# A change to a kernel

A Trainium2 kernel in raw Bass. Each change is traced through the code before it is run; then its result is given, and at the end why.

## The inputs

From the reference program:

~~~python
D_MODEL = 1024
BATCH = 1
SEQ = 256
DEPTH = 2
MEM_LEN = 256
EPS = 1e-6
N_A = DEPTH // 2
N_B = DEPTH - N_A
SSM_EXPAND = 2
D_INNER = SSM_EXPAND * D_MODEL
SSM_HEADDIM = 64
SSM_HEADS = D_INNER // SSM_HEADDIM
SSM_GROUPS = 4
SSM_HPG = SSM_HEADS // SSM_GROUPS
D_STATE = 128
D_CONV = 4
SSD_CHUNK = 256
CONV_DIM = D_INNER + 2 * SSM_GROUPS * D_STATE
IN_PROJ_DIM = D_INNER + CONV_DIM + SSM_HEADS
ATT_HEADS = 16
ATT_HEADDIM = D_MODEL // ATT_HEADS
MOBA_BLOCK = 256
MOBA_TOPK = 3
Q_CHUNK = 64
REL_BUCKETS = 32
REL_MAX_DIST = 128
MEM_HEADS = 4
MEM_HEADDIM = D_MODEL // MEM_HEADS
D_FF = -(-8 * D_MODEL // (3 * 256)) * 256
SEQ_ALIGN = 256
kernel_name = 'yoco_ssd_moba_hybrid'
_drawn_inputs = setup_inputs
def setup_inputs(seed: int = 0) -> dict:
    key = jax.random.key(seed)
    ks = jax.random.split(key, 32)
    f32 = jnp.float32
    D = D_MODEL
    def nrm(k, shape, fan_in):
        return jax.random.normal(k, shape, f32) * (fan_in ** -0.5)
    def gain(k, shape):
        return 1.0 + 0.05 * jax.random.normal(k, shape, f32)
    dt0 = jnp.exp(jax.random.uniform(ks[7], (N_A, SSM_HEADS), f32)
                  * (math.log(0.1) - math.log(0.001)) + math.log(0.001))
    dt0 = jnp.maximum(dt0, 1e-4)
    return {
        'x': jax.random.normal(ks[0], (BATCH, SEQ, D), f32),
        'mem': jax.random.normal(ks[1], (BATCH, MEM_LEN, D), f32),
        'mix_pre_g': gain(ks[2], (DEPTH, D)),
        'mix_post_g': gain(ks[3], (DEPTH, D)),
        'ssm_w_in': nrm(ks[4], (N_A, D, IN_PROJ_DIM), D),
        'ssm_conv_w': nrm(ks[5], (N_A, D_CONV, CONV_DIM), D_CONV),
        'ssm_conv_b': 0.01 * jax.random.normal(ks[6], (N_A, CONV_DIM), f32),
        'ssm_dt_bias': dt0 + jnp.log(-jnp.expm1(-dt0)),
        'ssm_a_log': jnp.log(jax.random.uniform(ks[8], (N_A, SSM_HEADS), f32, 1.0, 16.0)),
        'ssm_d': gain(ks[9], (N_A, SSM_HEADS)),
        'ssm_norm_g': gain(ks[10], (N_A, D_INNER)),
        'ssm_w_out': nrm(ks[11], (N_A, D_INNER, D), D_INNER),
        'kv_norm_g': gain(ks[12], (D,)),
        'w_kv': nrm(ks[13], (D, 2 * D), D),
        'moba_w_q': nrm(ks[14], (N_B, D, D), D),
        'moba_w_o': nrm(ks[15], (N_B, D, D), D),
        'rel_bias': 0.5 * jax.random.normal(ks[16], (REL_BUCKETS, ATT_HEADS), f32),
        'mem_norm_g': gain(ks[17], (D,)),
        'mem_pre_g': gain(ks[18], (DEPTH, D)),
        'mem_post_g': gain(ks[19], (DEPTH, D)),
        'mem_w_q': nrm(ks[20], (DEPTH, D, D), D),
        'mem_w_kv': nrm(ks[21], (DEPTH, D, 2 * D), D),
        'mem_w_o': nrm(ks[22], (DEPTH, D, D), D),
        'ffn_pre_g': gain(ks[23], (DEPTH, D)),
        'ffn_post_g': gain(ks[24], (DEPTH, D)),
        'ffn_w_gu': nrm(ks[25], (DEPTH, D, 2 * D_FF), D),
        'ffn_w_down': nrm(ks[26], (DEPTH, D_FF, D), D_FF),
    }
def setup_inputs(seed=0):
    import zlib
    import numpy as np
    out = dict(_drawn_inputs(seed))
    spreads = {}
    factors = {'ssm_conv_b': 4.614}
    for name, (base, spread) in spreads.items():
        noise = np.random.default_rng([zlib.crc32(name.encode()), seed]).standard_normal(out[name].shape)
        drawn = base * np.exp(spread * noise) if base else spread * noise
        out[name] = jnp.asarray(drawn.astype(out[name].dtype))
    for name, factor in factors.items():
        out[name] = (out[name] * factor).astype(out[name].dtype)
    return out
~~~

## The kernel

This version passes the check below. Parts that the changes do not touch are left out, as marked.

~~~python
import math
from contextlib import ExitStack
import concourse.bass as bass
from concourse import mybir
F32, F32R, BF16 = mybir.dt.float32, mybir.dt.float32r, mybir.dt.bfloat16
ALU = mybir.AluOpType
ACT = mybir.ActivationFunctionType
AX = mybir.AxisListType
P = 128
D = 1024
S = 256
ST = S // P
KD = D // P
EPS = 1e-6
DI = 2 * D
SSM_HEADS, SSM_GROUPS, NSTATE, HD = 32, 4, 128, 64
XT = DI // P
CONV = DI + 2 * SSM_GROUPS * NSTATE
CT = CONV // P
GT = XT // SSM_GROUPS
TAPS = 4
DFF = 2816
FT = DFF // P
AH = 16
MH = 4
BUCKETS, MAX_DIST = 32, 128
SLOTS = 4
UNIT = 2048
TC = UNIT // KD
MR = UNIT // D
NEG = -1e30
G_ROW, D_ROW = 32, 64
CAUS = P + S
C_ID, C_TRI, C_CAUS, C_HOT, C_END = 0, P, P + S, 2 * P + S, 2 * P + 2 * S
ORDER = [
    ("xbc", "T", CONV // TC), ("z", "T", DI // TC),
    ("k0", "T", 4), ("v0", "V", 4),
    ("w_out", "M", DI // P // MR),
    ("q0", "T", 4), ("wo0", "M", 4),
    ("gu0", "T", 2 * DFF // TC), ("down0", "M", FT // MR),
    ("mq", "T", 4), ("mk", "T", 4), ("mv", "V", 4), ("mo", "M", 4),
    ("k1", "T", 4), ("v1", "V", 4),
    ("q1", "T", 4), ("wo1", "M", 4),
    ("gu1", "T", 2 * DFF // TC), ("down1", "M", FT // MR),
]
PIECES = [
    ("xbc", 0, 12), ("z", 0, 8), ("k0", 0, 4), ("v0", 0, 2), ("w_out", 0, 8), ("v0", 2, 2),
    ("q0", 0, 4), ("wo0", 0, 4), ("k1", 0, 2), ("gu0", 0, 22), ("down0", 0, 11), ("k1", 2, 2),
    ("mq", 0, 4), ("v1", 0, 1), ("mk", 0, 4), ("mv", 0, 4), ("v1", 1, 1), ("mo", 0, 4), ("v1", 2, 2),
    ("q1", 0, 4), ("wo1", 0, 4), ("gu1", 0, 22), ("down1", 0, 11),
]
SSD_FILLS = {1: ("k0", 0, 0), 3: ("k0", 0, 1), 4: ("k0", 1, 0), 6: ("k0", 1, 1), 7: ("k0", 2, 0), 9: ("k0", 2, 1),
             10: ("k0", 3, 0), 12: ("k0", 3, 1), 13: ("v0", 0, 0), 15: ("v0", 0, 1), 16: ("v0", 1, 0), 17: ("v0", 1, 1)}
KIND = {name: kind for name, kind, _ in ORDER}
U = {}
NAME_OF = []
for _name, _first, _count in PIECES:
    for _i in range(_first, _first + _count):
        U[(_name, _i)] = len(NAME_OF)
        NAME_OF.append((_name, _i))
NUNITS = len(NAME_OF)
def freed_by(name, i):
    if name == "params" or name == "xbc":
        return "dve"
    if name in ("gu0", "gu1"):
        return "dve" if i % 2 else "act"
    return "act"
BANKED = [("params", 0), ("dt", 0)] + [n for n in NAME_OF if KIND[n[0]] != "M"]
V_OF = {n: v for v, n in enumerate(BANKED)}
FREED = []
# ... lines 71 to 75 left out
def reversed_last(ap):
    dims = [list(d) for d in ap.ap]
    step, n = dims[-1]
    dims[-1] = [-step, n]
    return bass.AP(ap.tensor, ap.offset + step * (n - 1), dims)
def program(nc, A, out):
    bias_rows = nc.dram_tensor("bias_rows", [AH, 3 * P], F32).ap()
    def row_tiles(w, k0, k, c0, c):
        return w[k0 * P:(k0 + k) * P, c0:c0 + c].rearrange("(k p) n -> p k n", p=P)
    w_in = A["ssm_w_in"][0]
    def unit_source(name, i):
        if name == "xbc":
            return row_tiles(w_in, 0, KD, DI + i * TC, TC)
        if name == "z":
# ... lines 90 to 107 left out
    with ExitStack() as ctx:
        at = [16512]
        def place(name, shape, dtype, offset=None):
            size = math.prod(shape[1:]) * (2 if dtype == BF16 else 4)
            where = at[0] if offset is None else offset
            if offset is None:
                at[0] += -(-size // 32) * 32
            return nc.alloc_sbuf_tensor_at(name, shape, dtype, offset=where)
        def sem(name):
            return ctx.enter_context(nc.semaphore(name))
# ... lines 118 to 135 left out
        stats = place("stats", [P, 6, 32], F32)
        gT = place("gT", [P, XT], F32)
        dT = place("dT", [P, XT], F32)
        small = place("small", [P, 8], F32)
        eps_col, one_col = small[:, 0:1], small[:, 1:2]
        phase = at[0]
        PHASE = 49152
        at[0] += PHASE
        scratch = at[0]
        z = place("z", [P, XT, S], F32, phase)
        xbc = place("xbc", [P, CT, S], F32, phase + 16384)
        y_lo = place("y_lo", [P, XT, S], F32R, phase)
        y_hi = place("y_hi", [P, XT, S], F32R, phase + 16384)
        cw = place("cw", [P, TAPS * CT + CT], F32, phase + 40960)
        dtw = place("dtw", [P, KD, SSM_HEADS], F32, phase + 41472)
        dtw_hi = place("dtw_hi", [P, KD, SSM_HEADS], F32R, phase + 42496)
        dtw_lo = place("dtw_lo", [P, KD, SSM_HEADS], F32R, phase + 43520)
        par_rows = place("par_rows", [P, 2, P], F32, phase + 44544)
        d_pair = place("d_pair", [P, 2], F32, phase + 46080)
        dt_row = place("dt_row", [P, 2, SSM_HEADS], F32, phase + 46112)
        dtc = place("dtc", [P, 8, ST, SSM_HEADS], F32, phase + 46368)
        relb = place("relb", [BUCKETS, AH], F32, phase + 48416)
        mbias = place("mbias", [P, AH, CAUS], F32, phase)
        mqT = place("mqT", [P, KD, S], F32, phase + 24576)
        mkT = place("mkT", [P, KD, S], F32, phase + 32768)
        mV = place("mV", [P, ST, D], F32, phase + 40960)
        qT = place("qT", [P, KD, S], F32, phase)
        hT_hi = place("hT_hi", [P, FT, S], F32R, phase)
        hT_lo = place("hT_lo", [P, FT, S], F32R, phase + FT * S * 4)
        def shared(name, shape, dtype, offset):
            t = place(name, shape, dtype, scratch + offset)
            return t, offset + math.prod(shape[1:]) * (2 if dtype == BF16 else 4)
        conv_acc, o = shared("conv_acc", [P, 2, 2, S], F32, 0)
        xtok, o = shared("xtok", [P, 2, ST, P], F32, 0)
        decay, o = shared("decay", [P, 2, CAUS], F32, o)
        mt, o = shared("mt", [P, 4, CAUS], F32, o)
        cbT, o = shared("cbT", [P, 2, CAUS], F32, o)
        mask_bf, o = shared("mask_bf", [P, P], BF16, max(o, 4096))
        id_bf, o = shared("id_bf", [P, P], BF16, o)
        id_r, o = shared("id_r", [P, SSM_HEADS], F32R, o)
        cumT_hi, o = shared("cumT_hi", [P, S], F32R, o)
        cumT_lo, o = shared("cumT_lo", [P, S], F32R, o)
        ycum, o = shared("ycum", [P, 2, S], F32, o)
        rs, o = shared("rs", [P, 2, S], F32, o)
        end_ssd = o
        prob, o = shared("prob", [P, 2, ST, S], F32, 0)
        probT, o = shared("probT", [P, 2, ST, S], F32, o)
        mstat, o = shared("mstat", [P, 4, ST * MH], F32, o)
        sc, o2 = shared("sc", [P, 2, 2, CAUS], F32, 0)
        scT, o2 = shared("scT", [P, 2, 2, CAUS], F32, o2)
        bstat, o2 = shared("bstat", [P, 4, 4 * AH // 2], F32, o2)
        gate, o3 = shared("gate", [P, 2, 2, S], F32, 0)
        hval, o3 = shared("hval", [P, 2, 2, S], F32, o3)
        top = scratch + max(end_ssd, o, o2, o3)
        assert top <= 229368, top
        bank = ctx.enter_context(nc.psum_tensor("bank", [P, 8, 512], F32))
# ... lines 192 to 215 left out
        dt_ready, cum_mm, cum_hi, cum_ready = sem("dt_ready"), sem("cum_mm"), sem("cum_hi"), sem("cum_ready")
        brow_mm, brow_ready, brow_stored = sem("brow_mm"), sem("brow_ready"), sem("brow_stored")
        conv_first, conv_silu = sem("conv_first"), sem("conv_silu")
        cb_mm, cb_ready = sem("cb_mm"), sem("cb_ready")
        xtok_mm, xtok_ready = sem("xtok_mm"), sem("xtok_ready")
        row_mm, decay_ready, mt_ready = sem("row_mm"), sem("decay_ready"), sem("mt_ready")
        y_mm, y_ready, ysq_ready, ssq_mm, rs_ready = sem("y_mm"), sem("y_ready"), sem("ysq_ready"), sem("ssq_mm"), sem("rs_ready")
# ... lines 223 to 230 left out
        class Own:
            def __init__(self, eng, s):
                self.eng, self.sem, self.n = eng, s, 0
            def mark(self, ins):
                ins.then_inc(self.sem, 1)
                self.n += 1
            def wait(self, i=0, per=0):
                self.eng.wait_ge(self.sem, self.n + i * per if per else self.n)
        TURN_GAIN = [A["mix_pre_g"][0], A["mem_norm_g"], A["mem_pre_g"][0], A["ffn_pre_g"][0],
                     A["mix_pre_g"][1], A["kv_norm_g"], A["mem_pre_g"][1], A["ffn_pre_g"][1]]
        POST_GAIN = [A["mix_post_g"][0], A["mem_post_g"][0], A["ffn_post_g"][0],
                     A["mix_post_g"][1], A["mem_post_g"][1], A["ffn_post_g"][1]]
        POST_TURN = [2, 3, 4, 6, 7, None]
        M_OF_POST = ["w_out", "wo0", "down0", "mo", "wo1", "down1"]
        def stat_col(n, t, after):
            return 4 + 4 * n + (2 * t + after if POST_TURN[n] is not None else t)
        def last_unit(name):
            return max(u for (n, _), u in U.items() if n == name)
        def units_ahead(n):
            last = last_unit(M_OF_POST[n])
            return last + (2 if last + 1 < NUNITS and NAME_OF[last + 1][0] == "gu1" else 3)
        def every_row(row):
            return bass.AP(row.tensor, row.offset, [[0, P]] + [list(d) for d in row.ap])
        block = ctx.enter_context(nc.Block())
        @block.sync
        def _(sp):
            def load(u, slot_out=None):
                name, i = NAME_OF[u]
                if u >= SLOTS:
                    sp.wait_ge(w_used, u - SLOTS + 1)
                src = unit_source(name, i)
                dst = raw[:, u % SLOTS, :].rearrange("p (k n) -> p k n", n=src.shape[-1])
                sp.dma_start(dst, src).then_inc(w_loaded[u % SLOTS], 16)
# ... lines 264 to 268 left out
            sp.dma_start(par_rows[0:CT, 1, :], A["ssm_conv_b"][0].rearrange("(c p) -> c p", p=P)).then_inc(par_loaded, 16)
            sp.dma_start(par_rows[G_ROW:G_ROW + XT, 1, :], A["ssm_norm_g"][0].rearrange("(c p) -> c p", p=P)).then_inc(par_loaded, 16)
            sp.dma_start(d_pair[D_ROW:D_ROW + XT, :], A["ssm_d"][0].rearrange("(c e) -> c e", e=2)).then_inc(par_loaded, 16)
            sp.dma_start(dtw[:], row_tiles(w_in, 0, KD, DI + CONV, SSM_HEADS)).then_inc(par_loaded, 16)
            for u in range(NUNITS):
# ... lines 274 to 279 left out
        def _(pool):
# ... lines 281 to 289 left out
            pool.dma_start(post_row[:], every_row(POST_GAIN[0])).then_inc(post_loaded, 16)
            pool.wait_ge(brow_ready, 1)
            pool.dma_start(bias_rows, brows[:]).then_inc(brow_stored, 16)
            for n in range(6):
# ... lines 294 to 300 left out
                if n == 2:
                    pool.wait_ge(w_used, last_unit("down0") + 1)
                    pool.wait_ge(brow_stored, 16)
                    for c0, c, base in ((0, S, 0), (S, P, P)):
                        src = bass.AP(bias_rows.tensor, base, [[1, P], [3 * P, AH], [1, c]])
                        pool.dma_start(mbias[:, :, c0:c0 + c], src).then_inc(bias_loaded, 16)
                    pool.wait_ge(u_ready, 10)
                    pool.dma_start(pre_row[:], every_row(TURN_GAIN[5])).then_inc(pre_loaded, 16)
        @block.tensor
        def _(pe):
            ident = const[:, C_ID:C_ID + P]
            tri_ones = const[:, C_TRI:C_TRI + S]
            def product(dst, passes, first, last):
                for n, (a, b) in enumerate(passes):
                    ins = pe.matmul(dst, a, b, start=first and n == 0, stop=last and n == len(passes) - 1,
                                    skip_group_check=True)
                return ins
            def t_unit(slot, b, act_hi, act_lo, halves=range(2)):
                for c in halves:
                    for k in range(KD):
                        cols = slice(k * TC + c * P, k * TC + (c + 1) * P)
                        wh, wl = hi[:, slot, cols], lo[:, slot, cols]
                        ins = product(bank[:, b, c * S:(c + 1) * S],
                                      [(wh, act_hi[:, k, :]), (wh, act_lo[:, k, :]), (wl, act_hi[:, k, :])],
                                      k == 0, k == KD - 1)
                return ins
            def v_unit(slot, b, act_hi, act_lo, halves=range(2)):
                for t in halves:
                    for k in range(KD):
                        cols = slice(k * TC, (k + 1) * TC)
                        ah, al = act_hi[:, k, t * P:(t + 1) * P], act_lo[:, k, t * P:(t + 1) * P]
                        ins = product(bank[:, b, t * TC:(t + 1) * TC],
                                      [(ah, hi[:, slot, cols]), (ah, lo[:, slot, cols]), (al, hi[:, slot, cols])],
                                      k == 0, k == KD - 1)
                return ins
            def banked(name, i, act_hi, act_lo):
                u, v = U[(name, i)], V_OF[(name, i)]
                e, n = FREED[v - 2]
                pe.wait_ge(t_out[e], n)
                pe.wait_ge(w_lo_done, u + 1)
                f = t_unit if KIND[name] == "T" else v_unit
                f(u % SLOTS, v % 2, act_hi, act_lo).then_inc(w_used, 1)
            def fill(name, *units):
                for i in units:
                    banked(name, i, memT_hi, memT_lo)
            def fill_half(name, i, half):
                u, v = U[(name, i)], V_OF[(name, i)]
                if half == 0:
                    e, n = FREED[v - 2]
                    pe.wait_ge(t_out[e], n)
                    pe.wait_ge(w_lo_done, u + 1)
                f = t_unit if KIND[name] == "T" else v_unit
                ins = f(u % SLOTS, v % 2, memT_hi, memT_lo, [half])
                if half:
                    ins.then_inc(w_used, 1)
# ... lines 356 to 402 left out
            def turn_done(k):
                pe.wait_ge(turn_lo, 4 * k + 4)
# ... lines 405 to 413 left out
            for t in range(ST):
                for k in range(KD):
                    ah, al = actT_hi[:, k, t * P:(t + 1) * P], actT_lo[:, k, t * P:(t + 1) * P]
                    ins = product(bank[:, 1, t * SSM_HEADS:(t + 1) * SSM_HEADS],
                                  [(ah, dtw_hi[:, k, :]), (ah, dtw_lo[:, k, :]), (al, dtw_hi[:, k, :])],
                                  k == 0, k == KD - 1)
            ins.then_inc(dt_mm, 1)
            loop_t("xbc", 3, lambda j, i: ("dve", i * 4 + j))
            pe.wait_ge(dt_ready, 1)
            adt = dtc[:, 6]
            product(bank[:, 2, 0:32], [(tri_ones[:, 0:P], adt[:, 0, :])], True, True)
            product(bank[:, 2, 32:64], [(tri_ones[:, P:S], adt[:, 0, :]), (tri_ones[:, 0:P], adt[:, 1, :])], True, True)
            product(bank[0:SSM_HEADS, 3, 0:S], [(adt[:, 0, :], tri_ones)], True, False)
            product(bank[0:SSM_HEADS, 3, P:S], [(adt[:, 1, :], tri_ones[:, 0:P])], False, True).then_inc(cum_mm, 1)
            turn(1)
            loop_t("z", 2, lambda j, i: ("act", i * 4 + j))
            pe.wait_ge(rows_loaded, 64)
            pe.wait_ge(cum_ready, 1)
            product(bank[0:AH, 2, 0:S], [(relb[:], hot[:])], True, True).then_inc(brow_mm, 1)
            turn_done(1)
            pe.wait_ge(conv_silu, CT // 2)
            def ssd_y(j):
                g = j // GT
                for e in range(2):
                    h = 2 * j + e
                    pe.wait_ge(mt_ready, h + 1)
                    if e == 0:
                        if j >= 2:
                            pe.wait_ge(y_ready, j - 1)
                    rows = slice(e * HD, (e + 1) * HD)
                    pe.matmul(bank[rows, 3 + j % 2 * 3, 0:S], xtok[:, j % 2, 0, rows], mt[:, h % 4, 0:S],
                              start=True, stop=False, skip_group_check=True)
                    ins = pe.matmul(bank[rows, 3 + j % 2 * 3, P:S], xtok[:, j % 2, 1, rows], mt[:, h % 4, S:CAUS],
                                    start=False, stop=True, skip_group_check=True)
                ins.then_inc(y_mm, 1)
            def ssd_ssq(j):
                pe.wait_ge(ysq_ready, j + 1)
                if j % GT == 0 and j:
                    pe.wait_ge(rs_ready, j // GT)
                product(bank[:, 7, 0:S], [(tri_ones[:, P:S], ycum[:, j % 2, :])], j % GT == 0, j % GT == GT - 1).then_inc(ssq_mm, 1)
            for j in range(XT + 2):
                if j < XT:
                    g = j // GT
                    if j % GT == 0:
                        if g:
                            pe.wait_ge(xtok_ready, j)
                        else:
                            pe.wait_ge(brow_ready, 1)
                        Bt, Ct = xbc[:, XT + g, :], xbc[:, XT + SSM_GROUPS + g, :]
                        product(bank[:, 2, 0:S], [(Bt[:, 0:P], Ct)], True, True)
                        product(bank[:, 2, S:CAUS], [(Bt[:, P:S], Ct[:, P:S])], True, True).then_inc(cb_mm, 1)
                    if j % GT == 0:
                        pe.wait_ge(cb_ready, g + 1)
                    else:
                        pe.wait_ge(xtok_ready, j)
                    for t in range(ST):
                        ins = pe.transpose(bank[:, 2, t * P:(t + 1) * P], xbc[:, j, t * P:(t + 1) * P], ident)
                    ins.then_inc(xtok_mm, 1)
                    for e in range(2):
                        h = 2 * j + e
                        if h >= 2:
                            pe.wait_ge(decay_ready, h - 1)
                        one = id_r[:, h:h + 1].broadcast_to([P, P])
                        row = bank[:, 4 + h % 2, :]
                        for dst, l0, l1 in ((row[:, 0:S], 0, S), (row[:, S:CAUS], P, S)):
                            pe.matmul(dst, one, cumT_hi[:, l0:l1], start=True, stop=False, skip_group_check=True)
                            pe.matmul(dst, one, cumT_lo[:, l0:l1], start=False, stop=False, skip_group_check=True)
                            ins = pe.matmul(dst[:, 0:P], id_bf[:], mask_bf[:], start=False, stop=True, skip_group_check=True)
                        ins.then_inc(row_mm, 1)
                    if j in SSD_FILLS:
                        fill_half(*SSD_FILLS[j])
                if 1 <= j <= XT:
                    ssd_y(j - 1)
                if j >= 2:
                    ssd_ssq(j - 2)
                if j >= XT and j in SSD_FILLS:
                    fill_half(*SSD_FILLS[j])
            pe.wait_ge(rs_ready, SSM_GROUPS)
            m_part("w_out", y_hi, y_lo, lambda i: pe.wait_ge(y_lo_done, i * MR // GT + 1))
            turn(2, "v0", 2)
            def memory_attention(layer):
                h0 = layer * MH
                for name in ("q", "k", "v"):
                    e, n = FREED[V_OF[(f"{name}{layer}", 3)]]
                    pe.wait_ge(t_out[e], n)
                for s in range(MH + 2):
                    if s < MH:
# ... lines 501 to 503 left out
                        for t in range(ST):
                            for kk in range(2):
                                ins = pe.matmul(bank[:, b, t * S:(t + 1) * S], qT[:, 2 * s + kk, t * P:(t + 1) * P],
                                                memK[:, 2 * s + kk, :], start=kk == 0, stop=kk == 1, skip_group_check=True)
                        ins.then_inc(a_mm, 1)
                    if 1 <= s <= MH:
# ... lines 510 to 518 left out
                    if s >= 2:
# ... lines 520 to 523 left out
                        for d in range(2):
                            for m in range(ST):
                                c = (2 * h + d) * P
                                ins = pe.matmul(bank[:, 2 + h % 2, d * S:(d + 1) * S], memV[:, m, c:c + P],
                                                probT[:, h % 2, m, :], start=m == 0, stop=m == 1, skip_group_check=True)
                        ins.then_inc(a_out, 1)
            def qkv(name):
                for i in range(4):
                    banked(name, i, actT_hi, actT_lo)
            def feed_forward(layer):
                name = f"gu{layer}"
                a0, d0 = FREED[V_OF[(name, 0)]][1] - 1, FREED[V_OF[(name, 1)]][1] - 1
                loop_t(name, 5, lambda j, i: (("act", "dve")[j % 2], i * 2 + ((a0, d0)[j % 2] + j // 2)))
                for i in (20, 21):
                    banked(name, i, actT_hi, actT_lo)
                m_part(f"down{layer}", hT_hi, hT_lo, lambda i: pe.wait_ge(h_lo, 11 * layer + i + 1))
# ... lines 540 to 597 left out
        def _(act):
            own = Own(act, act_step)
            done = [0]
            def hi_unit(u, i=0, per=0):
                count = 16 * (u // SLOTS + 1)
                act.wait_ge(w_loaded[u % SLOTS], i * 16 + count if per else count)
                act.activation(hi[:, u % SLOTS, :], raw[:, u % SLOTS, :], ACT.Copy).then_inc(w_hi_done, 1)
            def hi_upto(u):
                while done[0] <= min(u, NUNITS - 1):
                    hi_unit(done[0])
                    done[0] += 1
            def statistic(c, t, src):
                act.activation(ntmp[:, t, :], src, ACT.Square, accum_out=stats[:, 0, c:c + 1]).then_inc(sum_ready, 1)
                act.wait_ge(sum_ready, c + 1)
                own.mark(act.activation(stats[:, 1, c:c + 1], stats[:, 0, c:c + 1], ACT.Ln, bias=eps_col, scale=1.0 / D))
                own.wait()
                act.activation(stats[:, 2, c:c + 1], stats[:, 1, c:c + 1], ACT.Exp, scale=-0.5).then_inc(stat_ready, 1)
            def turn(k, dst):
                for t in range(ST):
                    for half in range(2):
                        act.wait_ge(turned, 4 * k + 2 * t + half + 1)
                        act.activation(dst[:, half * 4:half * 4 + 4, t * P:(t + 1) * P],
                                       bank[:, 4 + 2 * t + half, :].rearrange("p (q n) -> p q n", n=P),
                                       ACT.Copy).then_inc(turn_hi, 1)
            def tiles(b):
                return bank[:, b, :].rearrange("p (c n) -> p c n", n=S)
            def copy_out(name, i):
# ... lines 625 to 633 left out
                else:
                    dst = dst[:, 2 * i:2 * i + 2, :]
                act.activation(dst, src, ACT.Copy).then_inc(t_out["act"], 1)
            def copies(name, *units):
                for i in units:
                    hi_upto(U[(name, i)] + 2)
                    copy_out(name, i)
            def m_part(name):
                hi_upto(last_unit(name) + 1)
# ... lines 643 to 662 left out
            act.wait_ge(par_loaded, 80)
            act.activation(dtw_hi[:], dtw[:], ACT.Copy).then_inc(dtw_hi_done, 1)
            turn(0, actT_hi)
            hi_upto(1)
            act.wait_ge(dt_mm, 1)
            act.activation(dtc[:, 0], bank[:, 1, 0:ST * SSM_HEADS].rearrange("p (t h) -> p t h", t=ST), ACT.Copy).then_inc(t_out["act"], 1)
            act.wait_ge(dt_biased, 1)
            own.mark(act.activation(dtc[:, 2], dtc[:, 1], ACT.Abs))
# ... lines 671 to 679 left out
            def silu_conv(i, j):
                act.wait_ge(t_out["dve"], i * 4 + (j + 2))
                act.activation(xbc[:, bass.ds(i * 8 + 2 * j, 2), :], conv_acc[:, j % 2], ACT.Silu).then_inc(conv_silu, 1)
            with act.Fori(0, 3) as i:
                for j in range(4):
# ... lines 685 to 692 left out
                    ins.then_inc(conv_first, 1)
                silu_conv(i, 3)
            act.wait_ge(cum_mm, 1)
            act.activation(cumT_hi[0:SSM_HEADS, :], bank[0:SSM_HEADS, 3, 0:S], ACT.Copy).then_inc(cum_hi, 1)
            turn(1, memT_hi)
            with act.Fori(0, 2) as i:
                for j in range(4):
                    hi_unit(14 + j, i, 4)
                    act.wait_ge(w_used, i * 4 + (12 + j + 1))
                    act.activation(z[:, bass.ds(i * 8 + 2 * j, 2), :], tiles(j % 2), ACT.Silu).then_inc(t_out["act"], 1)
            done[0] = 22
            act.preload_act_table_set("natural_log_exp_and_others")
            for j in range(XT + 3):
                if j < XT:
                    g = j // GT
                    if j % GT == 0:
                        act.wait_ge(cb_mm, g + 1)
                        act.activation(cbT[:, g % 2, :], bank[:, 2, 0:CAUS], ACT.Copy).then_inc(cb_ready, 1)
                    act.wait_ge(xtok_mm, j + 1)
                    act.activation(xtok[:, j % 2], bank[:, 2, 0:S].rearrange("p (t n) -> p t n", n=P), ACT.Copy).then_inc(xtok_ready, 1)
                    for h in (2 * j, 2 * j + 1):
                        act.wait_ge(row_mm, h + 1)
                        if h >= 2:
                            act.wait_ge(mt_ready, h - 1)
                        row = bank[:, 4 + h % 2, :]
                        act.activation(decay[:, h % 2, 0:S], row[:, 0:S], ACT.Exp, bias=dtc[:, 7, 0, h:h + 1])
                        act.activation(decay[:, h % 2, S:CAUS], row[:, S:CAUS], ACT.Exp, bias=dtc[:, 7, 1, h:h + 1]).then_inc(decay_ready, 1)
                if 1 <= j <= XT:
                    act.wait_ge(y_ready, j)
                    if j >= 3:
                        act.wait_ge(ssq_mm, j - 2)
                    act.activation(ycum[:, (j - 1) % 2, :], z[:, j - 1, :], ACT.Square).then_inc(ysq_ready, 1)
                if j >= 2 and (j - 2) % GT == GT - 1 and j - 2 < XT:
                    act.wait_ge(ssq_mm, j - 1)
                    own.mark(act.activation(rs[:, 0, :], bank[:, 7, 0:S], ACT.Ln, bias=eps_col, scale=1.0 / (GT * P)))
                    own.wait()
                    act.activation(rs[:, 1, :], rs[:, 0, :], ACT.Exp, scale=-0.5).then_inc(rs_ready, 1)
                if j >= 3 and (j - 3) % GT == GT - 1:
                    g = (j - 3) // GT
                    act.wait_ge(yn_ready, g + 1)
                    act.activation(y_hi[:, g * GT:(g + 1) * GT, :], z[:, g * GT:(g + 1) * GT, :], ACT.Copy).then_inc(y_hi_done, 1)
                if j in SSD_FILLS:
                    name, i, half = SSD_FILLS[j]
                    if half == 0:
                        hi_upto(U[(name, i)] + 2)
                    else:
                        if name == "k0" and i == 0:
                            act.wait_ge(brow_stored, 16)
                        copy_out(name, i)
            m_part("w_out")
            norms(0)
# ... lines 744 to 746 left out
            def memory_attention(layer):
                for s in range(MH + 2):
# ... lines 749 to 757 left out
                    if 1 <= s <= MH:
                        act.wait_ge(a_turned, layer * MH + s)
                        act.activation(probT[:, (s - 1) % 2], tiles(6 + (s - 1) % 2), ACT.Copy).then_inc(a_probT, 1)
                    if s >= 2:
                        h = s - 2
                        act.wait_ge(a_out, layer * MH + h + 1)
                        act.activation(actT_hi[:, 2 * h:2 * h + 2, :], tiles(2 + h % 2), ACT.Copy).then_inc(a_hi, 1)
            def feed_forward(layer):
                name = f"gu{layer}"
# ... lines 767 to 769 left out
                def unit(j, i, per, tile):
                    hi_unit(u0 + 2 + j, i, per)
                    act.wait_ge(w_used, i * 4 + (u0 + j + 1) if per else u0 + j + 1)
                    if j % 2 == 0:
                        act.activation(gate[:, j // 2 % 2], tiles((v0 + j) % 2), ACT.Silu).then_inc(t_out["act"], 1)
                    else:
                        act.wait_ge(t_out["dve"], i * 2 + (d0 + j // 2 + 1) if per else d0 + j // 2 + 1)
                        act.activation(hT_hi[:, tile, :], hval[:, j // 2 % 2], ACT.Copy).then_inc(h_hi, 1)
                with act.Fori(0, 5) as i:
                    for j in range(4):
# ... lines 780 to 803 left out
            for s in range(pairs + 2):
# ... lines 805 to 812 left out
                if 1 <= s <= pairs:
                    act.wait_ge(b_turned, s)
                    act.activation(scT[:, (s - 1) % 2], bank[:, 6:8, 0:CAUS], ACT.Copy).then_inc(b_probT, 1)
                if s >= 2:
                    p = s - 2
                    act.wait_ge(b_out, p + 1)
                    src = reversed_last(bank[:, 2 + p % 2, 0:S].rearrange("p (t n) -> p t n", n=P))
                    act.activation(actT_hi[:, p, :].rearrange("p (t n) -> p t n", n=P), src, ACT.Copy).then_inc(b_hi, 1)
            copies("v1", 1)
            m_part("mo")
# ... lines 823 to 835 left out
        def _(dve):
            own = Own(dve, dve_step)
            done = [0]
            def lo_unit(u, i=0, per=0):
                dve.wait_ge(w_hi_done, i * 4 + (u + 1) if per else u + 1)
                s = u % SLOTS
                dve.tensor_tensor(lo[:, s, :], raw[:, s, :], hi[:, s, :].bitcast(F32), ALU.subtract).then_inc(w_lo_done, 1)
            def lo_upto(u):
                while done[0] <= min(u, NUNITS - 1):
                    lo_unit(done[0])
                    done[0] += 1
            def tiles(b):
                return bank[:, b, :].rearrange("p (c n) -> p c n", n=S)
            def inverse_rms(c):
                total, _, r, v, step, result = [stats[:, n, c:c + 1] for n in range(6)]
                dve.wait_ge(sum_ready, c + 1)
                own.mark(dve.tensor_scalar(v, total, -0.5 / D, -0.5 * EPS, ALU.mult, ALU.add))
                own.wait()
                dve.wait_ge(stat_ready, c + 1)
                own.mark(dve.scalar_tensor_tensor(out=step, in0=r, scalar=v, in1=r, op0=ALU.mult, op1=ALU.mult))
                own.wait()
                own.mark(dve.tensor_scalar(result, step, 1.5, r, ALU.add, ALU.mult))
                own.wait()
            def normalise(k, c, t, src, fresh=True):
                if fresh:
                    inverse_rms(c)
                if t == 0:
                    dve.wait_ge(pre_loaded, 16 * (k + 1))
                dve.scalar_tensor_tensor(out=ntmp[:, t, :], in0=src[:, t, :], scalar=stats[:, 5, c:c + 1],
                                         in1=pre_row[:], op0=ALU.mult, op1=ALU.mult).then_inc(u_ready, 1)
            def turn(k, dst_hi, dst_lo):
                for t in range(ST):
                    for half in range(2):
                        dve.wait_ge(turn_hi, 4 * k + 2 * t + half + 1)
                        part = (slice(None), slice(half * 4, half * 4 + 4), slice(t * P, (t + 1) * P))
                        dve.tensor_tensor(dst_lo[part], bank[:, 4 + 2 * t + half, :].rearrange("p (q n) -> p q n", n=P),
                                          dst_hi[part].bitcast(F32), ALU.subtract).then_inc(turn_lo, 1)
            def m_part(name):
                lo_upto(last_unit(name) + 1)
# ... lines 875 to 887 left out
            def fills(name, *units):
                for i in units:
                    lo_upto(U[(name, i)] + 2)
# ... lines 891 to 900 left out
            d_rows = slice(D_ROW, D_ROW + XT)
            dve.tensor_copy(par_rows[d_rows, 1, :].rearrange("c (e n) -> c e n", e=2), d_pair[d_rows, :].unsqueeze(2).broadcast_to([XT, 2, HD])).then_inc(consts_made, 1)
            for t in range(ST):
                normalise(0, t, t, x)
# ... lines 905 to 910 left out
            dve.tensor_copy(gT[:], bank[:, 0, P + G_ROW:P + G_ROW + XT])
            dve.tensor_copy(dT[:], bank[:, 0, P + D_ROW:P + D_ROW + XT]).then_inc(t_out["dve"], 1)
            lo_upto(1)
            dve.wait_ge(t_out["act"], 1)
# ... lines 915 to 936 left out
            with dve.Fori(0, 3) as i:
                n0 = own.n
                per = 8
                for j in range(4):
                    lo_unit(2 + j, i, 4)
                    dve.wait_ge(conv_first, i * 4 + (j + 1))
                    for tap in (2, 1, 0):
# ... lines 944 to 951 left out
                        if tap:
                            own.mark(ins)
                        else:
                            ins.then_inc(t_out["dve"], 1)
                assert own.n - n0 == per
            own.n += 2 * per
            done[0] = 14
            dve.wait_ge(cum_mm, 1)
            own.mark(dve.tensor_scalar(dtc[:, 7], bank[:, 2, 0:ST * SSM_HEADS].rearrange("p (t h) -> p t h", t=ST), -1.0, None, ALU.mult))
            dve.wait_ge(cum_hi, 1)
            dve.tensor_tensor(cumT_lo[0:SSM_HEADS, :], bank[0:SSM_HEADS, 3, 0:S], cumT_hi[0:SSM_HEADS, :].bitcast(F32), ALU.subtract).then_inc(cum_ready, 1)
            turn(1, memT_hi, memT_lo)
            with dve.Fori(0, 2) as i:
                for j in range(4):
                    lo_unit(14 + j, i, 4)
            done[0] = 22
            dve.wait_ge(brow_mm, 1)
            dve.tensor_copy(brows[:, 0:S], bank[0:AH, 2, 0:S]).then_inc(brow_ready, 1)
            dve.wait_ge(t_out["act"], FREED[V_OF[("z", 7)]][1])
            for j in range(XT + 3):
                if j < XT:
                    g = j // GT
                    if j % GT == 0:
                        dve.wait_ge(cb_ready, g + 1)
                    if j >= 2:
                        dve.wait_ge(y_mm, j - 1)
                    for h in (2 * j, 2 * j + 1):
                        dve.wait_ge(decay_ready, h + 1)
                        for t, c0, c1 in ((0, 0, S), (1, S, CAUS)):
                            ins = dve.scalar_tensor_tensor(out=mt[:, h % 4, c0:c1], in0=decay[:, h % 2, c0:c1],
                                                           scalar=dtc[:, 5, t, h:h + 1], in1=cbT[:, g % 2, c0:c1],
                                                           op0=ALU.mult, op1=ALU.mult)
                        ins.then_inc(mt_ready, 1)
                if 1 <= j <= XT:
                    c = j - 1
                    dve.wait_ge(y_mm, j)
                    own.mark(dve.scalar_tensor_tensor(out=xbc[:, c, :], in0=xbc[:, c, :], scalar=dT[:, c:c + 1],
                                                      in1=bank[:, 3 + c % 2 * 3, 0:S], op0=ALU.mult, op1=ALU.add))
                    own.wait()
                    dve.tensor_tensor(z[:, c, :], z[:, c, :], xbc[:, c, :], ALU.mult).then_inc(y_ready, 1)
                if j >= 2 and (j - 2) % GT == GT - 1 and j - 2 < XT:
                    g = (j - 2) // GT
                    dve.wait_ge(rs_ready, g + 1)
                    dve.wait_ge(y_ready, GT * (g + 1))
                    for c in range(g * GT, (g + 1) * GT):
                        ins = dve.scalar_tensor_tensor(out=z[:, c, :], in0=z[:, c, :], scalar=gT[:, c:c + 1],
                                                       in1=rs[:, 1, :], op0=ALU.mult, op1=ALU.mult)
                    ins.then_inc(yn_ready, 1)
                if j >= 3 and (j - 3) % GT == GT - 1:
                    g = (j - 3) // GT
                    group = slice(g * GT, (g + 1) * GT)
                    dve.wait_ge(y_hi_done, g + 1)
                    dve.tensor_tensor(y_lo[:, group, :], z[:, group, :], y_hi[:, group, :].bitcast(F32), ALU.subtract).then_inc(y_lo_done, 1)
                if j in SSD_FILLS and SSD_FILLS[j][2] == 0:
                    fills(*SSD_FILLS[j][0:2])
            m_part("w_out")
            update(0)
            turn(2, actT_hi, actT_lo)
            def memory_attention(layer):
                scale = (D // MH) ** -0.5
                for s in range(MH + 2):
                    n = layer * MH + s
# ... lines 1014 to 1031 left out
            def feed_forward(layer):
# ... lines 1033 to 1036 left out
                def unit(j, i, per, tile):
                    lo_unit(u0 + 2 + j, i, per)
                    if j % 2:
                        b = j // 2 % 2
                        dve.wait_ge(w_used, i * 4 + (u0 + j + 1) if per else u0 + j + 1)
                        dve.wait_ge(t_out["act"], i * 2 + (a0 + j // 2 + 1) if per else a0 + j // 2 + 1)
                        dve.tensor_tensor(hval[:, b], tiles((v0 + j) % 2), gate[:, b], ALU.mult).then_inc(t_out["dve"], 1)
                        dve.wait_ge(h_hi, i * 2 + (h0 + j // 2 + 1) if per else h0 + j // 2 + 1)
                        dve.tensor_tensor(hT_lo[:, tile, :], hval[:, b], hT_hi[:, tile, :].bitcast(F32), ALU.subtract).then_inc(h_lo, 1)
                with dve.Fori(0, 5) as i:
# ... lines 1047 to 1122 left out
_INS = ["x", "mem", "mix_pre_g", "mix_post_g", "ssm_w_in", "ssm_conv_w", "ssm_conv_b", "ssm_dt_bias", "ssm_a_log",
        "ssm_d", "ssm_norm_g", "ssm_w_out", "kv_norm_g", "w_kv", "moba_w_q", "moba_w_o", "rel_bias", "mem_norm_g",
        "mem_pre_g", "mem_post_g", "mem_w_q", "mem_w_kv", "mem_w_o", "ffn_pre_g", "ffn_post_g", "ffn_w_gu", "ffn_w_down"]
def kernel(**inputs):
# ... lines 1127 to 1133 left out
    A = {}
    for name in _INS + ["consts"]:
        a = arrays[f"in_{name}_dram"]
        A[name] = nc.dram_tensor(f"in_{name}_dram", a.shape, _mybir.dt.from_np(a.dtype), kind="ExternalInput").ap()
    out = nc.dram_tensor("out_0_dram", (1, S, D), F32, kind="ExternalOutput").ap()
# ... lines 1139 to 1142 left out
~~~

## The check

Each version is built for the chip and then run in the instruction-level simulator with its race detector on. The run must end, and the outputs must be finite and agree with the reference within bounds. A version can fail by a data race, a semaphore race, a deadlock, NaN or inf, wrong values, a read of memory that it has not written, or a refusal by the build. The simulator fills memory that was never written with NaN and refuses most reads of bytes that still belong to an earlier tile.

## Change 1, to the kernel above

~~~diff
--- before.py
+++ after.py
@@ -49,6 +49,8 @@
     ("mq", 0, 4), ("v1", 0, 1), ("mk", 0, 4), ("mv", 0, 4), ("v1", 1, 1), ("mo", 0, 4), ("v1", 2, 2),
     ("q1", 0, 4), ("wo1", 0, 4), ("gu1", 0, 22), ("down1", 0, 11),
 ]
+LAG = 2
+CB_STEP = 1
 SSD_FILLS = {1: ("k0", 0, 0), 3: ("k0", 0, 1), 4: ("k0", 1, 0), 6: ("k0", 1, 1), 7: ("k0", 2, 0), 9: ("k0", 2, 1),
              10: ("k0", 3, 0), 12: ("k0", 3, 1), 13: ("v0", 0, 0), 15: ("v0", 0, 1), 16: ("v0", 1, 0), 17: ("v0", 1, 1)}
 KIND = {name: kind for name, kind, _ in ORDER}
@@ -154,6 +156,8 @@
         d_pair = place("d_pair", [P, 2], F32, phase + 46080)
         dt_row = place("dt_row", [P, 2, SSM_HEADS], F32, phase + 46112)
         dtc = place("dtc", [P, 8, ST, SSM_HEADS], F32, phase + 46368)
+        cbT = place("cbT", [P, 2, CAUS], F32, phase + 40960)
+        ycum = place("ycum", [P, 2, S], F32, phase + 44032)
         relb = place("relb", [BUCKETS, AH], F32, phase + 48416)
         mbias = place("mbias", [P, AH, CAUS], F32, phase)
         mqT = place("mqT", [P, KD, S], F32, phase + 24576)
@@ -166,16 +170,14 @@
             t = place(name, shape, dtype, scratch + offset)
             return t, offset + math.prod(shape[1:]) * (2 if dtype == BF16 else 4)
         conv_acc, o = shared("conv_acc", [P, 2, 2, S], F32, 0)
-        xtok, o = shared("xtok", [P, 2, ST, P], F32, 0)
+        xtok, o = shared("xtok", [P, 3, ST, P], F32, 0)
         decay, o = shared("decay", [P, 2, CAUS], F32, o)
-        mt, o = shared("mt", [P, 4, CAUS], F32, o)
-        cbT, o = shared("cbT", [P, 2, CAUS], F32, o)
+        mt, o = shared("mt", [P, 6, CAUS], F32, o)
         mask_bf, o = shared("mask_bf", [P, P], BF16, max(o, 4096))
         id_bf, o = shared("id_bf", [P, P], BF16, o)
         id_r, o = shared("id_r", [P, SSM_HEADS], F32R, o)
         cumT_hi, o = shared("cumT_hi", [P, S], F32R, o)
         cumT_lo, o = shared("cumT_lo", [P, S], F32R, o)
-        ycum, o = shared("ycum", [P, 2, S], F32, o)
         rs, o = shared("rs", [P, 2, S], F32, o)
         end_ssd = o
         prob, o = shared("prob", [P, 2, ST, S], F32, 0)
@@ -441,9 +443,9 @@
                         if j >= 2:
                             pe.wait_ge(y_ready, j - 1)
                     rows = slice(e * HD, (e + 1) * HD)
-                    pe.matmul(bank[rows, 3 + j % 2 * 3, 0:S], xtok[:, j % 2, 0, rows], mt[:, h % 4, 0:S],
+                    pe.matmul(bank[rows, 3 + j % 2 * 3, 0:S], xtok[:, j % 3, 0, rows], mt[:, h % 6, 0:S],
                               start=True, stop=False, skip_group_check=True)
-                    ins = pe.matmul(bank[rows, 3 + j % 2 * 3, P:S], xtok[:, j % 2, 1, rows], mt[:, h % 4, S:CAUS],
+                    ins = pe.matmul(bank[rows, 3 + j % 2 * 3, P:S], xtok[:, j % 3, 1, rows], mt[:, h % 6, S:CAUS],
                                     start=False, stop=True, skip_group_check=True)
                 ins.then_inc(y_mm, 1)
             def ssd_ssq(j):
@@ -451,20 +453,18 @@
                 if j % GT == 0 and j:
                     pe.wait_ge(rs_ready, j // GT)
                 product(bank[:, 7, 0:S], [(tri_ones[:, P:S], ycum[:, j % 2, :])], j % GT == 0, j % GT == GT - 1).then_inc(ssq_mm, 1)
-            for j in range(XT + 2):
+            def ssd_cb(g):
+                Bt, Ct = xbc[:, XT + g, :], xbc[:, XT + SSM_GROUPS + g, :]
+                product(bank[:, 2, 0:S], [(Bt[:, 0:P], Ct)], True, True)
+                product(bank[:, 2, S:CAUS], [(Bt[:, P:S], Ct[:, P:S])], True, True).then_inc(cb_mm, 1)
+            pe.wait_ge(brow_ready, 1)
+            ssd_cb(0)
+            for j in range(XT + LAG + 1):
                 if j < XT:
                     g = j // GT
-                    if j % GT == 0:
-                        if g:
-                            pe.wait_ge(xtok_ready, j)
-                        else:
-                            pe.wait_ge(brow_ready, 1)
-                        Bt, Ct = xbc[:, XT + g, :], xbc[:, XT + SSM_GROUPS + g, :]
-                        product(bank[:, 2, 0:S], [(Bt[:, 0:P], Ct)], True, True)
-                        product(bank[:, 2, S:CAUS], [(Bt[:, P:S], Ct[:, P:S])], True, True).then_inc(cb_mm, 1)
-                    if j % GT == 0:
-                        pe.wait_ge(cb_ready, g + 1)
-                    else:
+                    if j % GT == CB_STEP + 1 or j == 0:
+                        pe.wait_ge(cb_ready, (j + GT - 1) // GT + (j == 0))
+                    if j:
                         pe.wait_ge(xtok_ready, j)
                     for t in range(ST):
                         ins = pe.transpose(bank[:, 2, t * P:(t + 1) * P], xbc[:, j, t * P:(t + 1) * P], ident)
@@ -480,12 +480,15 @@
                             pe.matmul(dst, one, cumT_lo[:, l0:l1], start=False, stop=False, skip_group_check=True)
                             ins = pe.matmul(dst[:, 0:P], id_bf[:], mask_bf[:], start=False, stop=True, skip_group_check=True)
                         ins.then_inc(row_mm, 1)
+                    if j % GT == CB_STEP and g + 1 < SSM_GROUPS:
+                        pe.wait_ge(xtok_ready, j + 1)
+                        ssd_cb(g + 1)
                     if j in SSD_FILLS:
                         fill_half(*SSD_FILLS[j])
-                if 1 <= j <= XT:
-                    ssd_y(j - 1)
-                if j >= 2:
-                    ssd_ssq(j - 2)
+                if LAG <= j < XT + LAG:
+                    ssd_y(j - LAG)
+                if j > LAG:
+                    ssd_ssq(j - LAG - 1)
                 if j >= XT and j in SSD_FILLS:
                     fill_half(*SSD_FILLS[j])
             pe.wait_ge(rs_ready, SSM_GROUPS)
@@ -702,14 +705,16 @@
                     act.activation(z[:, bass.ds(i * 8 + 2 * j, 2), :], tiles(j % 2), ACT.Silu).then_inc(t_out["act"], 1)
             done[0] = 22
             act.preload_act_table_set("natural_log_exp_and_others")
-            for j in range(XT + 3):
+            def copy_cb(g):
+                act.wait_ge(cb_mm, g + 1)
+                act.activation(cbT[:, g % 2, :], bank[:, 2, 0:CAUS], ACT.Copy).then_inc(cb_ready, 1)
+            copy_cb(0)
+            for j in range(XT + LAG + 2):
+                c = j - LAG
                 if j < XT:
                     g = j // GT
-                    if j % GT == 0:
-                        act.wait_ge(cb_mm, g + 1)
-                        act.activation(cbT[:, g % 2, :], bank[:, 2, 0:CAUS], ACT.Copy).then_inc(cb_ready, 1)
                     act.wait_ge(xtok_mm, j + 1)
-                    act.activation(xtok[:, j % 2], bank[:, 2, 0:S].rearrange("p (t n) -> p t n", n=P), ACT.Copy).then_inc(xtok_ready, 1)
+                    act.activation(xtok[:, j % 3], bank[:, 2, 0:S].rearrange("p (t n) -> p t n", n=P), ACT.Copy).then_inc(xtok_ready, 1)
                     for h in (2 * j, 2 * j + 1):
                         act.wait_ge(row_mm, h + 1)
                         if h >= 2:
@@ -717,18 +722,20 @@
                         row = bank[:, 4 + h % 2, :]
                         act.activation(decay[:, h % 2, 0:S], row[:, 0:S], ACT.Exp, bias=dtc[:, 7, 0, h:h + 1])
                         act.activation(decay[:, h % 2, S:CAUS], row[:, S:CAUS], ACT.Exp, bias=dtc[:, 7, 1, h:h + 1]).then_inc(decay_ready, 1)
-                if 1 <= j <= XT:
-                    act.wait_ge(y_ready, j)
-                    if j >= 3:
-                        act.wait_ge(ssq_mm, j - 2)
-                    act.activation(ycum[:, (j - 1) % 2, :], z[:, j - 1, :], ACT.Square).then_inc(ysq_ready, 1)
-                if j >= 2 and (j - 2) % GT == GT - 1 and j - 2 < XT:
-                    act.wait_ge(ssq_mm, j - 1)
+                    if j % GT == CB_STEP and g + 1 < SSM_GROUPS:
+                        copy_cb(g + 1)
+                if 0 <= c < XT:
+                    act.wait_ge(y_ready, c + 1)
+                    if c >= 2:
+                        act.wait_ge(ssq_mm, c - 1)
+                    act.activation(ycum[:, c % 2, :], z[:, c, :], ACT.Square).then_inc(ysq_ready, 1)
+                if c > 0 and c % GT == 0:
+                    act.wait_ge(ssq_mm, c)
                     own.mark(act.activation(rs[:, 0, :], bank[:, 7, 0:S], ACT.Ln, bias=eps_col, scale=1.0 / (GT * P)))
                     own.wait()
                     act.activation(rs[:, 1, :], rs[:, 0, :], ACT.Exp, scale=-0.5).then_inc(rs_ready, 1)
-                if j >= 3 and (j - 3) % GT == GT - 1:
-                    g = (j - 3) // GT
+                if c > 1 and c % GT == 1:
+                    g = c // GT - 1
                     act.wait_ge(yn_ready, g + 1)
                     act.activation(y_hi[:, g * GT:(g + 1) * GT, :], z[:, g * GT:(g + 1) * GT, :], ACT.Copy).then_inc(y_hi_done, 1)
                 if j in SSD_FILLS:
@@ -968,37 +975,37 @@
             dve.wait_ge(brow_mm, 1)
             dve.tensor_copy(brows[:, 0:S], bank[0:AH, 2, 0:S]).then_inc(brow_ready, 1)
             dve.wait_ge(t_out["act"], FREED[V_OF[("z", 7)]][1])
-            for j in range(XT + 3):
+            for j in range(XT + LAG + 2):
+                c = j - LAG
                 if j < XT:
                     g = j // GT
                     if j % GT == 0:
                         dve.wait_ge(cb_ready, g + 1)
-                    if j >= 2:
-                        dve.wait_ge(y_mm, j - 1)
+                    if j >= 3:
+                        dve.wait_ge(y_mm, j - 2)
                     for h in (2 * j, 2 * j + 1):
                         dve.wait_ge(decay_ready, h + 1)
                         for t, c0, c1 in ((0, 0, S), (1, S, CAUS)):
-                            ins = dve.scalar_tensor_tensor(out=mt[:, h % 4, c0:c1], in0=decay[:, h % 2, c0:c1],
+                            ins = dve.scalar_tensor_tensor(out=mt[:, h % 6, c0:c1], in0=decay[:, h % 2, c0:c1],
                                                            scalar=dtc[:, 5, t, h:h + 1], in1=cbT[:, g % 2, c0:c1],
                                                            op0=ALU.mult, op1=ALU.mult)
                         ins.then_inc(mt_ready, 1)
-                if 1 <= j <= XT:
-                    c = j - 1
-                    dve.wait_ge(y_mm, j)
+                if 0 <= c < XT:
+                    dve.wait_ge(y_mm, c + 1)
                     own.mark(dve.scalar_tensor_tensor(out=xbc[:, c, :], in0=xbc[:, c, :], scalar=dT[:, c:c + 1],
                                                       in1=bank[:, 3 + c % 2 * 3, 0:S], op0=ALU.mult, op1=ALU.add))
                     own.wait()
                     dve.tensor_tensor(z[:, c, :], z[:, c, :], xbc[:, c, :], ALU.mult).then_inc(y_ready, 1)
-                if j >= 2 and (j - 2) % GT == GT - 1 and j - 2 < XT:
-                    g = (j - 2) // GT
+                if c > 0 and c % GT == 0:
+                    g = c // GT - 1
                     dve.wait_ge(rs_ready, g + 1)
                     dve.wait_ge(y_ready, GT * (g + 1))
-                    for c in range(g * GT, (g + 1) * GT):
-                        ins = dve.scalar_tensor_tensor(out=z[:, c, :], in0=z[:, c, :], scalar=gT[:, c:c + 1],
+                    for k in range(g * GT, (g + 1) * GT):
+                        ins = dve.scalar_tensor_tensor(out=z[:, k, :], in0=z[:, k, :], scalar=gT[:, k:k + 1],
                                                        in1=rs[:, 1, :], op0=ALU.mult, op1=ALU.mult)
                     ins.then_inc(yn_ready, 1)
-                if j >= 3 and (j - 3) % GT == GT - 1:
-                    g = (j - 3) // GT
+                if c > 1 and c % GT == 1:
+                    g = c // GT - 1
                     group = slice(g * GT, (g + 1) * GT)
                     dve.wait_ge(y_hi_done, g + 1)
                     dve.tensor_tensor(y_lo[:, group, :], z[:, group, :], y_hi[:, group, :].bitcast(F32), ALU.subtract).then_inc(y_lo_done, 1)
~~~

### Trace

1. Hunks in order.
   - `LAG = 2` and `CB_STEP = 1` are new constants.
   - `cbT` and `ycum` move from scratch to `phase + 40960` and `phase + 44032`.
   - Scratch: `xtok` grows from 2 to 3 slots, `mt` from 4 to 6; `cbT` and `ycum` leave.
   - PE `ssd_y`: indices become `j % 3` and `h % 6`.
   - PE main loop: `ssd_cb(g)` becomes a function writing bank 2, with `cb_mm`. Group 0 goes before the loop, later groups at `j % GT == CB_STEP`. The `cb_ready` wait is rewritten; `ssd_y` and `ssd_ssq` lag one trip more.
   - ACT: `copy_cb` (bank 2 to `cbT`, `cb_ready`) goes before the loop and after the decay work; `xtok` uses `j % 3`; square, rs and y_hi steps are re-indexed by `c = j - LAG`.
   - DVE: `mt` uses `h % 6`, the guard becomes `y_mm >= j - 2` from j = 3, and the rest is re-indexed by `c`.

2. Constants: XT = 16, SSM_GROUPS = 4, GT = 4, CAUS = 384, CT = 24, S = 256.

3. Placement of `cbT`. It takes 2·384·4 = 3072 bytes, 40960 to 44032; `xbc` ends at 16384 + 24·1024 = 40960, so they only touch. It covers `cw` (to 41440), `dtw`, `dtw_hi` and part of `dtw_lo`. Could a reader of those still be live at `copy_cb(0)`? ACT waits `cb_mm >= 1`. PE reached that after `pe.wait_ge(conv_silu, CT // 2)`, that is 12, and each silu waited `t_out["dve"]`, incremented by the last tap that reads the weights. The dt product reads `dtw_hi` and `dtw_lo`, and ACT waited `dt_mm` long before. Nothing live remains there on the printed lines.

4. Placement of `ycum`. 2·256·4 = 2048 bytes, 44032 to 46080, ending where `d_pair` begins. It covers the tail of `dtw_lo` and `par_rows` (44544 to 45568). `par_rows` feeds bank 0 for `gT` and `dT`; those copies precede the conv loop on DVE and raise `t_out["dve"]`. The first square comes after `y_ready >= 1`, which closes it. ACT writes `ycum` and PE reads it under the same name.

5. Scratch. `xtok` 3072, `decay` 3072 and `mt` 9216 end at 15360; formerly four buffers ended at 14336, but the later 2048-byte `ycum` is gone, so `end_ssd` is smaller by 1024. No space problem arises.

6. Does the first PE trip line up? `ssd_cb(0)` follows `brow_ready >= 1`, so DVE's copy out of bank 2 is complete. At j = 0 the condition `j == 0` gives (0 + 3)//4 + 1 = 1, so PE waits `cb_ready >= 1`, which `copy_cb(0)` raises. The j = 0 transposes into bank 2 therefore follow ACT's read.

7. PE trip j = 1. `xtok_ready >= 1`, transposes into bank 2, `xtok_mm` = 2, rows for h = 2, 3. Then `j % GT == CB_STEP` holds with g + 1 = 1: `pe.wait_ge(xtok_ready, j + 1)` waits 2, so ACT has emptied bank 2; `ssd_cb(1)` writes columns 0:384 and raises `cb_mm` to 2. This write is ordered.

8. PE trip j = 2. Here j % 4 = 2 = CB_STEP + 1, so the wait runs: `pe.wait_ge(cb_ready, (j + GT - 1) // GT + (j == 0))` gives (2 + 3)//4 + 0 = 5//4 = 1. The counter is 1 after `copy_cb(0)` and 2 only after `copy_cb(1)`. The value 1 was already demanded at j = 0, so the wait holds nothing. Next, `pe.wait_ge(xtok_ready, j)` wants 2, already met at step 7. Then `pe.transpose(bank[:, 2, ...])` writes columns 0:256 of bank 2.

9. What does ACT do with bank 2 meanwhile? On its trip j = 1 the order is: the `xtok` copy (raising `xtok_ready` to 2), two rows of decay, then `copy_cb(1)`, which reads `bank[:, 2, 0:CAUS]`. That read comes after the increment PE used. Could another wait between `ssd_cb(1)` and the j = 2 transposes order it? Candidates on PE are:
   - `fill_half("k0", 0, 0)` at j = 1, with `pe.wait_ge(w_lo_done, u + 1)`. The unit is u = 12 + 8 = 20, so it waits for 21; both engines set `done[0] = 22` before this loop, so units 20 and 21 were already split. Its `t_out` wait is on `FREED[v - 2]`, a bank release that `copy_cb` does not raise.
   - `ssd_y` and `ssd_ssq`: with j = 1 both are skipped, since LAG is 2.
   - `decay_ready`: in trip 1 only h = 2 and 3 are waited for, with values 1 and 2, from ACT's trip j = 0; trip 2's own decay waits come after the transposes.
   None covers `copy_cb(1)`. The matmul time of the fill may in practice let ACT finish, but elapsed time is no order.

10. Consequence. PE's transpose write and ACT's copy touch the same bytes of bank 2 on all partitions with no semaphore between them. The Trainium skill's PSUM page states that two engines on the same bank and quadrant must be guarded, and that the chip does not arbitrate such a collision. If the transpose wins, `cbT[:, 1]` also gets transposed `xbc` in its first 256 columns.

11. Later trips repeat it. At j = 6 the formula gives 9//4 = 2, while `copy_cb(2)` raises 3. Trip j = 5 has no fill; its `ssd_y(3)` wants `mt_ready` 8 and `ssd_ssq(2)` wants `ysq_ready` 3, satisfied by DVE and ACT work of trip j = 4 or earlier, so the gap is open again. At j = 10 it gives 3 against 4. At j = 14 it gives 4, already late. The wait is one short for each of groups 1, 2 and 3.

12. Other reuse.
    - `xtok` slot 0 is rewritten at ACT j = 3; ACT waited `y_ready >= 1` at j = 2, which follows `y_mm` 1. Ordered.
    - `mt` slots 0 and 1 are rewritten at DVE j = 3 after `y_mm >= 1`. Ordered.
    - `cbT[:, 0]` is rewritten by `copy_cb(2)` at ACT j = 5, after decay of h = 11 waited `mt_ready >= 10`, past all eight readers of group 0. Ordered.
    - `ycum` is rewritten at c = 2 after `ssq_mm >= 1`. Ordered.

13. Does the lag deadlock? The rs step at ACT j = 6 (c = 4) wants `ssq_mm` 4; PE issues `ssd_ssq(3)` at j = 6, needing `ysq_ready` 4 from ACT j = 5. PE's `ssd_ssq(4)` at j = 7 wants `rs_ready` 1, available by then. Last trips: PE ends at j = 18 with `ssd_ssq(15)`, ACT and DVE end at j = 19 with c = 17, which does group 3. DVE's j = 3 guard wants `y_mm` 1, issued by PE at j = 2. No cycle appears. The y_hi write over group g of `xbc` follows `yn_ready`, after those tiles' readers.

14. Ranking. The only fault found is the short `cb_ready` wait, certain in the dependency graph from j = 2 and repeated at 6 and 10. Wrong values could follow on some timing, but the detector should meet the unordered bank 2 accesses first. The expected outcome is a data race between PE's transposes and ACT's `copy_cb(1)`.

Verdict before the run: it fails with a data race (chance of passing: 4 in 100).

### Result

The version failed with a data race.

~~~text
PsumBankConflict: PSUM bank conflict (core 0): PE WRITE(bank) and the earlier Activation READ(bank) both use PSUM bank 2, partitions 0-31, and nothing orders them: the earlier instruction is Activation instruction #105 and engine PE is only synchronized with Activation instructions through #100.
Prior Instruction I-5705 : ACT Activation wait:S[cb_mm]>=2 out=[dt.float32@cbT_81_set+384:[[768, 128], [1, 384]]] in=[dt.float32@bank_set+1024:[[4096, 128], [1, 384]], 0, 1, 0] func=ActivationFunctionType.Copy  update:S[cb_ready]++1
Current Instruction I-1061 :  PE Matmult wait:S[xtok_ready]>=2 out=[dt.float32@bank_set+1024:[[4096, 128], [1, 128]]] in=[dt.float32@const_62_set:[[512, 128], [1, 128]], dt.float32@xbc_70_set+512:[[6144, 128], [1, 128]]] start_tensor_calc=True stop_tensor_calc=True is_transpose=True tile_size=(128, 128) tile_position=(0, 0) 
~~~

## Trying a fix

Step 8 found it, with step 9: the PE Matmult is the j = 2 transpose writing bank 2, the Activation I-5705 (`cb_mm` >= 2) is `copy_cb(1)`; PE knows Activation only through #100, not #105. Required `cb_ready` counts are 1, 2, 3, 4 at j = 0, 2, 6, 10, never 5.

~~~diff
--- before.py
+++ after.py
@@ -464,5 +464,5 @@
                     g = j // GT
                     if j % GT == CB_STEP + 1 or j == 0:
-                        pe.wait_ge(cb_ready, (j + GT - 1) // GT + (j == 0))
+                        pe.wait_ge(cb_ready, min((j + GT - 1) // GT + 1, SSM_GROUPS))
                     if j:
                         pe.wait_ge(xtok_ready, j)
~~~

The wait now asks for 1, 2, 3 and 4 at j = 0, 2, 6 and 10, so every transpose follows the preceding `copy_cb`. At j = 14 the cap keeps 4; without it PE would wait for a fifth copy that never comes. ACT raises each count one trip earlier without needing the blocked PE trip, so no cycle appears. Buffers keep their sizes; a fault hidden in left-out lines remains the main risk. Chance of passing: 92 in 100.

The patched version passed the check.

The run confirms that the wait closes the reported pair and that the lag, the moved buffers and the added slots pass the simulator; the patched version was not run on a chip. The patch cures the fault. It gives up the unordered overlap of the transposes with `copy_cb`. At j = 14 the wait for 4 repeats the one at j = 10 and holds nothing new. The cap at j = 14 was not tested alone.

## Why change 1 failed

The rule that decides is on the Trainium skill's PSUM page: accesses of two engines to one bank and quadrant need a semaphore. A chip would be exposed too: that page reports a hardware error and wrong data when such accesses overlap; whether they overlap here is not run.

Before the change, `pe.wait_ge(cb_ready, g + 1)` sat between each group's product and the transposes of the same trip.

The trace in hindsight. Steps 8 and 9 decided it, and both hold: the wait gives 1, and no other PE wait covers `copy_cb(1)`.

Step 11's later sites, j = 6 and 10, recount as 2 against 3 and 3 against 4; the failing run stopped before them, so the race there was not seen. The patched version raises the value at both and keeps 4 at j = 14.

Steps 3, 4 and 9 lean partly on left-out lines: the tap reads, the transposes of `par_rows` and the `FREED` table. The patched version keeps the moved buffers, the six `mt` slots and the lag, so for the simulator its pass bears out what steps 3, 4, 12 and 13 conclude.

To carry over. When a PSUM product and its copy-out move to another loop trip, recompute the wait value before the next write of that bank: the write must be ordered after the copy just before it, by a wait for at least the count that this copy raises or by another wait that covers the copy.
